# A change to a kernel

A Trainium2 kernel in Tile. Each change is traced through the code before it is run; then its result is given, and at the end why.

## The inputs

From the reference program:

~~~python
D_MODEL = 1024
BATCH = 1
SEQ = 512
DEPTH = 2
N_A = DEPTH // 2
N_B = DEPTH - N_A
GLA_HEADS = 4
GLA_QK = D_MODEL // 2
GLA_V = D_MODEL
GLA_HEAD_K = GLA_QK // GLA_HEADS
GLA_HEAD_V = GLA_V // GLA_HEADS
GATE_RANK = 16
GATE_TAU = 16.0
GLA_CHUNK = 64
GLA_IN = 2 * GLA_QK + 2 * GLA_V + GATE_RANK
SB_HEADS = 16
SB_HEAD_DIM = D_MODEL // SB_HEADS
BLOCK_Q = 128
D_FF = 4 * D_MODEL
DEEPNORM_ALPHA = (2.0 * DEPTH) ** 0.25
DEEPNORM_BETA = (8.0 * DEPTH) ** -0.25
LN_EPS = 1e-5
RMS_EPS = 1e-6
kernel_name = "yoco_gla_stickbreaking_deepnorm"
_drawn_inputs = setup_inputs
def setup_inputs(seed: int = 0) -> dict:
    key = jax.random.key(seed)
    ks = jax.random.split(key, 16)
    nrm = lambda k, shape, s: jax.random.normal(k, shape, jnp.float32) * s
    return {
        "x": nrm(ks[0], (BATCH, SEQ, D_MODEL), 1.0),
        "gla_w_in": nrm(ks[1], (N_A, D_MODEL, GLA_IN), D_MODEL ** -0.5),
        "gla_w_a2": nrm(ks[2], (N_A, GATE_RANK, GLA_QK), GATE_RANK ** -0.5),
        "gla_b_a": nrm(ks[3], (N_A, GLA_QK), 0.1),
        "gla_norm_g": 1.0 + nrm(ks[4], (N_A, GLA_HEAD_V), 0.02),
        "gla_w_o": nrm(ks[5], (N_A, GLA_V, D_MODEL), GLA_V ** -0.5 * DEEPNORM_BETA),
        "kv_w": nrm(ks[6], (D_MODEL, 2 * D_MODEL), D_MODEL ** -0.5),
        "sb_w_q": nrm(ks[7], (N_B, D_MODEL, D_MODEL), D_MODEL ** -0.5),
        "sb_w_o": nrm(ks[8], (N_B, D_MODEL, D_MODEL), D_MODEL ** -0.5 * DEEPNORM_BETA),
        "mlp_w_up": nrm(ks[9], (DEPTH, D_MODEL, D_FF), D_MODEL ** -0.5),
        "mlp_w_down": nrm(ks[10], (DEPTH, D_FF, D_MODEL), D_FF ** -0.5 * DEEPNORM_BETA),
        "ln_g": 1.0 + nrm(ks[11], (DEPTH, 2, D_MODEL), 0.02),
        "ln_b": nrm(ks[12], (DEPTH, 2, D_MODEL), 0.02),
    }
def setup_inputs(seed=0):
    import zlib
    import numpy as np
    out = dict(_drawn_inputs(seed))
    spreads = {}
    factors = {'gla_b_a': 6.289, 'gla_norm_g': 8.0}
    for name, (base, spread) in spreads.items():
        noise = np.random.default_rng([zlib.crc32(name.encode()), seed]).standard_normal(out[name].shape)
        drawn = base * np.exp(spread * noise) if base else spread * noise
        out[name] = __import__('jax').numpy.asarray(drawn.astype(out[name].dtype))
    for name, factor in factors.items():
        out[name] = (out[name] * factor).astype(out[name].dtype)
    return out
~~~

## The kernel

This version passes the check below. Lines that stand in the diff are not repeated here, as marked.

~~~python
import math
from contextlib import ExitStack
import concourse.bass as bass
import concourse.tile as tile
from concourse import mybir
from concourse._compat import with_exitstack
F32 = mybir.dt.float32
F32R = mybir.dt.float32r
I32 = mybir.dt.int32
AF = mybir.ActivationFunctionType
ALU = mybir.AluOpType
P = 128
S = 512
D = 1024
NT = S // P
NK = D // P
DFF = 4096
QK = 512
HV = 256
GH = 4
RANK = 16
CH = 64
SBH = 16
DH = 64
# ... lines 25 to 31 stand in the diff
                gla_w_o, kv_w, sb_w_q, sb_w_o, mlp_w_up, mlp_w_down, ln_g, ln_b, out):
    nc = tc.nc
    x2 = x[0]
    out2 = out[0]
    w_in = gla_w_in[0]
    const = ctx.enter_context(tc.tile_pool(name="const", bufs=1))
    big = ctx.enter_context(tc.tile_pool(name="big", bufs=1))
    wts = ctx.enter_context(tc.tile_pool(name="wts", bufs=1))
    psp = ctx.enter_context(tc.tile_pool(name="psp", bufs=8, space=bass.MemoryType.PSUM))
    uid = [0]
    def nm(s):
        uid[0] += 1
        return f"{s}{uid[0]}"
    def bank():
        return psp.tile([P, 512], F32, tag="b", name=nm("ps"))
    def row_tile():
# ... lines 48 to 61 stand in the diff
    def pieces_512(w, r0, nkt, c0):
        got = []
        for kp in range(nkt // 2):
            hi, lo = split_piece(
                w[r0 + 256 * kp:r0 + 256 * kp + 256, c0:c0 + 512].rearrange("(a p) c -> p a c", p=P), 2)
            got += [(hi[:, 0, :], lo[:, 0, :]), (hi[:, 1, :], lo[:, 1, :])]
        return got
    def piece_128(w, c0):
        hi, lo = split_piece(w[:, c0:c0 + 128].rearrange("(a p) c -> p a c", p=P), 8)
        return [(hi[:, k, :], lo[:, k, :]) for k in range(8)]
    def mm3(ps, a, b, first, last):
# ... lines 73 to 133 stand in the diff
            nc.vector.scalar_tensor_tensor(ht[:, c], ht[:, c], mv[:, 0:1], g[:, c], op0=ALU.subtract, op1=ALU.mult)
# ... lines 135 to 324 stand in the diff
            sq = Split(1)
            for f in range(4):
# ... lines 327 to 475 stand in the diff
def kernel(**inputs):
    import numpy as _np
    import concourse.bacc as _bacc
    import concourse.tile as _tile
    from concourse import mybir as _mybir
    from concourse.bass_utils import run_bass_kernel_spmd as _run
    nc = _bacc.Bacc("TRN2", target_bir_lowering=False, num_devices=1)
    arrays, args = {}, []
    for name in _INS:
        a = _np.ascontiguousarray(inputs[name])
        arrays[f"in_{name}_dram"] = a
        args.append(nc.dram_tensor(f"in_{name}_dram", a.shape, _mybir.dt.from_np(a.dtype), kind="ExternalInput").ap())
    for i, (shape, dtype) in enumerate(_OUTS):
        dt = _mybir.dt.from_np(_np.dtype(dtype))
        args.append(nc.dram_tensor(f"out_{i}_dram", shape, dt, kind="ExternalOutput").ap())
    with _tile.TileContext(nc) as tc:
        yoco_kernel(tc, *args)
    r = _run(nc, [arrays], core_ids=[0])
    got = tuple(r.results[0][f"out_{i}_dram"] for i in range(len(_OUTS)))
    return got[0]
~~~

## The check

Each version is built for the chip and then run in the instruction-level simulator with its race detector on. The run must end, and the outputs must be finite and agree with the reference within bounds. A version can fail by a data race, a semaphore race, a deadlock, NaN or inf, wrong values, a read of memory that it has not written, or a refusal by the build. The simulator fills memory that was never written with NaN and refuses most reads of bytes that still belong to an earlier tile. Tile gives a tile its slot at its first write; tiles of one tag take their slots in the order in which the code first writes them, while other ready work may be reordered; a deadlock over slots is found when the kernel is built. The race detector takes semaphore waits and drains, with what follows from them, as order. Queue order serves between TensorE's matmuls and transposes, except in the row-tile case below; on another engine it does not order a compute instruction's write after an earlier compute instruction's read, whatever the distance. It also counts as data races, when nothing orders them, two engines on one PSUM bank and 32-partition quadrant, reads included; two matmuls from different row tiles of one tiling mode into one bank and quadrant; and two Pool instructions in which different Q7 cores both read or both write the same 16 partitions, the cores being counted from each operand's start partition. A wait on an engine's compute instruction covers its earlier compute instructions. Most reads of SBUF or PSUM bytes last written under another tensor's name are refused, padding included.

## Change 1, to the kernel above

~~~diff
--- before.py
+++ after.py
@@ -25,7 +25,6 @@
 ALPHA = 4.0 ** 0.25
 LN_EPS = 1e-5
 RMS_EPS = 1e-6
-BIG = 3.0e38
 ECAP = 2.0 ** 60
 @with_exitstack
 def yoco_kernel(ctx: ExitStack, tc: tile.TileContext, x, gla_w_in, gla_w_a2, gla_b_a, gla_norm_g,
@@ -48,14 +47,12 @@
         return big.tile([P, D], F32, tag="h", bufs=4, name=nm("h"))
     def unit(dtype):
         return big.tile([P, 4, 512], dtype, tag="T", bufs=8, name=nm("T"))
-    def work():
-        return wts.tile([P, 512], F32, tag="w2", bufs=6, name=nm("w"))
     def split_piece(src, a):
-        raw = wts.tile([P, 1024], F32, tag="raw", bufs=5, name=nm("raw"))
+        raw = wts.tile([P, 1024], F32, tag="raw", bufs=3, name=nm("raw"))
         nc.sync.dma_start(out=raw.rearrange("p (a b) -> p a b", a=a), in_=src)
-        hi = wts.tile([P, 1024], F32R, tag="hi", bufs=7, name=nm("hi"))
+        hi = wts.tile([P, 1024], F32R, tag="hi", bufs=6, name=nm("hi"))
         nc.scalar.activation(hi, raw, AF.Copy)
-        lo = wts.tile([P, 1024], F32R, tag="lo", bufs=7, name=nm("lo"))
+        lo = wts.tile([P, 1024], F32R, tag="lo", bufs=6, name=nm("lo"))
         nc.vector.tensor_tensor(lo, raw, hi.bitcast(F32), op=ALU.subtract)
         v = lambda w: w.rearrange("p (a b) -> p a b", a=a)
         return v(hi), v(lo)
@@ -73,61 +70,60 @@
         nc.tensor.matmul(ps, lhsT=a[0], rhs=b[0], start=first, stop=False)
         nc.tensor.matmul(ps, lhsT=a[0], rhs=b[1], start=False, stop=False)
         nc.tensor.matmul(ps, lhsT=a[1], rhs=b[0], start=False, stop=last)
+    def put(hi, lo, ps):
+        nc.scalar.activation(hi, ps, AF.Copy)
+        nc.vector.tensor_tensor(lo, ps, hi.bitcast(F32), op=ALU.subtract)
     class Split:
         def __init__(self, n=2):
-            self.hi = [unit(F32R) for _ in range(n)]
-            self.lo = [unit(F32R) for _ in range(n)]
+            self.hi, self.lo = [], []
+            for _ in range(n):
+                self.grow()
+        def grow(self):
+            self.hi.append(unit(F32R))
+            self.lo.append(unit(F32R))
         def k(self, kt, c0=0, cn=512):
             u, i = divmod(kt, 4)
             return self.hi[u][:, i, c0:c0 + cn], self.lo[u][:, i, c0:c0 + cn]
-        def put(self, u, i0, ni, c0, cn, ps):
-            hi = self.hi[u][:, i0:i0 + ni, c0:c0 + cn]
-            lo = self.lo[u][:, i0:i0 + ni, c0:c0 + cn]
-            nc.scalar.activation(hi, ps, AF.Copy)
-            nc.vector.tensor_tensor(lo, ps, hi.bitcast(F32), op=ALU.subtract)
     def transpose_into(sp, u, t, src):
         ps = bank()
         for i in range(4):
             nc.tensor.transpose(out=ps[:, 128 * i:128 * i + 128], in_=src[:, 128 * i:128 * i + 128], identity=ident)
-        sp.put(u, 0, 4, 128 * t, 128, ps.rearrange("p (a b) -> p a b", a=4))
+        c = slice(128 * t, 128 * t + 128)
+        put(sp.hi[u][:, :, c], sp.lo[u][:, :, c], ps.rearrange("p (a b) -> p a b", a=4))
     nc.scalar.preload_act_table_set("natural_log_exp_and_others")
-    def tri(name, dtype, val, fill, pattern, op, mult, base=0):
-        t = const.tile([P, P], dtype, name=name)
+    def tri(pool, name, dtype, val, fill, pattern, op, mult, base=0):
+        t = pool.tile([P, P], dtype, name=name)
         nc.gpsimd.memset(t, val)
         nc.gpsimd.affine_select(out=t, in_=t, pattern=pattern, compare_op=op, fill=fill, base=base,
                                 channel_multiplier=mult)
         return t
-    ident = tri("ident", F32, 0.0, 1.0, [[-1, P]], ALU.not_equal, 1)
-    ucum = tri("ucum", F32, -1.0 / 16.0, 0.0, [[1, P]], ALU.is_ge, -1)
-    nc.gpsimd.affine_select(out=ucum[:, CH:P], in_=ucum[:, CH:P], pattern=[[0, P - CH]], compare_op=ALU.is_ge,
-                            fill=0.0, base=-CH, channel_multiplier=1)
-    amask = tri("amask", I32, 1, 0.0, [[1, P]], ALU.is_ge, -1)
-    ntri = tri("ntri", F32, -1.0, 0.0, [[-1, P]], ALU.is_ge, 1)
-    nones = const.tile([P, CH], F32, name="nones")
-    nc.gpsimd.memset(nones, -1.0)
-    smask = tri("smask", F32, BIG, 0.0, [[1, P]], ALU.is_gt, -1)
-    mhalf = const.tile([P, 8], F32, name="mhalf")
+    ident = tri(const, "ident", F32, 0.0, 1.0, [[-1, P]], ALU.not_equal, 1)
+    mhalf = const.tile([P, GH * NT], F32, name="mhalf")
     nc.gpsimd.memset(mhalf, -0.5)
-    onerow = const.tile([32, 1], F32, name="onerow")
-    nc.gpsimd.memset(onerow, 0.0)
-    nc.gpsimd.affine_select(out=onerow, in_=onerow, pattern=[[0, 1]], compare_op=ALU.not_equal, fill=1.0,
-                            base=-RANK, channel_multiplier=1)
     def lnvec(l, i):
         g = const.tile([P, D], F32, tag="lng", name=nm("lng"))
         b = const.tile([P, D], F32, tag="lnb", name=nm("lnb"))
         nc.sync.dma_start(out=g, in_=ln_g[l, i].partition_broadcast(P))
         nc.sync.dma_start(out=b, in_=ln_b[l, i].partition_broadcast(P))
         return g, b
+    def small(n, tag):
+        return const.tile([P, n], F32, tag=tag, bufs=3, name=nm(tag))
+    def add_residual(ht, n, ps, first):
+        c = slice(512 * n, 512 * n + 512)
+        if first:
+            nc.vector.scalar_tensor_tensor(ht[:, c], ht[:, c], ALPHA, ps, op0=ALU.mult, op1=ALU.add)
+        else:
+            nc.vector.tensor_tensor(ht[:, c], ps, ht[:, c], op=ALU.add)
     def layer_norm(ht, vec):
         g, b = vec
-        st = const.tile([P, 2, 6], F32, tag="bst", bufs=2, name=nm("bst"))
+        st = const.tile([P, 2, 6], F32, tag="bst", bufs=3, name=nm("bst"))
         for n in range(2):
             nc.vector.bn_stats(out=st[:, n, :], in_=ht[:, 512 * n:512 * n + 512])
-        mv = const.tile([P, 2], F32, tag="mv", bufs=2, name=nm("mv"))
+        mv = small(2, "mv")
         nc.vector.bn_aggr(out=mv, in_=st)
-        ve = const.tile([P, 1], F32, tag="ve", bufs=2, name=nm("ve"))
+        ve = small(1, "ve")
         nc.vector.tensor_scalar(ve, mv[:, 1:2], LN_EPS, None, op0=ALU.add)
-        rs = const.tile([P, 1], F32, tag="rs", bufs=2, name=nm("rs"))
+        rs = small(1, "rs")
         nc.gpsimd.tensor_tensor(rs, ve, mhalf[:, 0:1], op=ALU.pow)
         for n in range(2):
             c = slice(512 * n, 512 * n + 512)
@@ -135,190 +131,234 @@
         for n in range(2):
             c = slice(512 * n, 512 * n + 512)
             nc.vector.scalar_tensor_tensor(ht[:, c], ht[:, c], rs, b[:, c], op0=ALU.mult, op1=ALU.add)
-    def add_residual(ht, n, ps, first):
-        c = slice(512 * n, 512 * n + 512)
-        if first:
-            nc.vector.scalar_tensor_tensor(ht[:, c], ht[:, c], ALPHA, ps, op0=ALU.mult, op1=ALU.add)
-        else:
-            nc.vector.tensor_tensor(ht[:, c], ps, ht[:, c], op=ALU.add)
+    def finish(mm, vec, hs, sp):
+        def turn(t):
+            for u in range(2):
+                transpose_into(sp, u, t, hs[t][:, 512 * u:512 * u + 512])
+        for t in range(NT):
+            mm(t)
+            layer_norm(hs[t], vec)
+            if t in (1, 2):
+                turn(t - 1)
+        return [lambda: turn(2), lambda: turn(3)]
+    def rows(sp, t, pcs, ks):
+        ps = bank()
+        for i, k in enumerate(ks):
+            mm3(ps, sp.k(k, 128 * t, 128), pcs[i], i == 0, i == len(ks) - 1)
+        return ps
+    def cols(sp, pcs):
+        ps = bank()
+        for k in range(8):
+            mm3(ps, pcs[k], sp.k(k), k == 0, k == 7)
+        return ps
+    K8 = range(8)
     gl = tc.tile_pool(name="gla", bufs=1, reuse_waits="tile")
     glp = gl.__enter__()
-    def g2(dtype=F32):
-        return glp.tile([P, 512], dtype, tag="g2", bufs=7, name=nm("g"))
+    amask = tri(glp, "amask", I32, 1, 0.0, [[1, P]], ALU.is_ge, -1)
+    onerow = glp.tile([CH, 1], F32, name="onerow")
+    nc.gpsimd.memset(onerow, 0.0)
+    nc.gpsimd.affine_select(out=onerow, in_=onerow, pattern=[[0, 1]], compare_op=ALU.not_equal, fill=1.0,
+                            base=-RANK, channel_multiplier=1)
+    def g2():
+        return glp.tile([P, 512], F32, tag="g2", bufs=14, name=nm("g"))
     xs = [row_tile() for _ in range(NT)]
     for t in range(NT):
-        nc.sync.dma_start(out=xs[t], in_=x2[128 * t:128 * t + 128, :])
+        for n in range(2):
+            nc.sync.dma_start(out=xs[t][:, 512 * n:512 * n + 512],
+                              in_=x2[128 * t:128 * t + 128, 512 * n:512 * n + 512])
     xT = Split()
     for t in range(NT):
         for u in range(2):
             transpose_into(xT, u, t, xs[t][:, 512 * u:512 * u + 512])
-    def proj_rows(sp, w, c0, evac, by_token, nkt=8, r0=0):
-        pcs = pieces_512(w, r0, nkt, c0)
-        k0 = r0 // 128
-        if by_token:
-            for t in range(NT):
-                ps = bank()
-                for k in range(nkt):
-                    mm3(ps, sp.k(k0 + k, 128 * t, 128), pcs[k], k == 0, k == nkt - 1)
-                evac(t, ps)
-        else:
-            pss = [bank() for _ in range(NT)]
-            for k in range(nkt):
-                for t in range(NT):
-                    mm3(pss[t], sp.k(k0 + k, 128 * t, 128), pcs[k], k == 0, k == nkt - 1)
-            for t in range(NT):
-                evac(t, pss[t])
     v0, v1 = unit(F32), unit(F32)
-    proj_rows(xT, w_in, 2 * QK, lambda t, ps: nc.scalar.activation(v0[:, t, :], ps, AF.Copy), False)
+    gmask = glp.tile([P, S], F32, name="gmask")
+    nc.gpsimd.memset(gmask, 1.0)
+    nc.gpsimd.memset(gmask.rearrange("p (c i) -> p c i", i=CH)[:, :, 0:1], 0.0)
     wa_raw = glp.tile([P, 8, RANK], F32, name="wa_raw")
     nc.sync.dma_start(out=wa_raw, in_=w_in[:, 2 * QK + 2 * D:].rearrange("(a p) c -> p a c", p=P))
-    wa = unit(F32R)
-    nc.vector.memset(wa.bitcast(F32), 0.0)
-    wa = wa.rearrange("p (s a) (b c) -> p s (a b) c", s=2, c=P)
-    wa_hi, wa_lo = wa[:, 0], wa[:, 1]
-    nc.scalar.activation(wa_hi[:, :, :RANK], wa_raw, AF.Copy)
-    nc.vector.tensor_tensor(wa_lo[:, :, :RANK], wa_raw, wa_hi[:, :, :RANK].bitcast(F32), op=ALU.subtract)
-    a2 = glp.tile([32, QK], F32, name="a2")
+    wa = glp.tile([P, 8, P], F32R, name="wa")
+    nc.gpsimd.memset(wa.bitcast(F32), 0.0)
+    nc.scalar.activation(wa[:, :, 0:RANK], wa_raw, AF.Copy)
+    nc.vector.tensor_tensor(wa[:, :, 32:32 + RANK], wa_raw, wa[:, :, 0:RANK].bitcast(F32), op=ALU.subtract)
+    a2 = glp.tile([CH, QK], F32, name="a2")
     nc.gpsimd.memset(a2, 0.0)
     nc.sync.dma_start(out=a2[:RANK, :], in_=gla_w_a2[0])
     nc.sync.dma_start(out=a2[RANK:RANK + 1, :], in_=gla_b_a[0:1, :])
+    nc.sync.dma_start(out=a2[32:32 + RANK, :], in_=gla_w_a2[0])
     normg = glp.tile([P, HV], F32, name="normg")
     nc.sync.dma_start(out=normg, in_=gla_norm_g[0].partition_broadcast(P))
+    pcs = pieces_512(w_in, 0, 8, 2 * QK)
+    for t in range(NT):
+        ps = rows(xT, t, pcs, K8)
+        nc.scalar.activation(v0[:, t, :], ps, AF.Copy)
     ps = bank()
     for k in range(8):
-        mm3(ps, (wa_hi[:, k, :], wa_lo[:, k, :]), xT.k(k), k == 0, k == 7)
-    a1 = glp.tile([32, S], F32, name="a1")
-    nc.scalar.activation(a1, ps[:32, :], AF.Identity, bias=onerow)
-    sp = unit(F32)
-    for t in range(NT):
+        xh, xl = xT.k(k)
+        nc.tensor.matmul(ps, lhsT=wa[:, k, :], rhs=xh, start=(k == 0), stop=False)
+        nc.tensor.matmul(ps, lhsT=wa[:, k, :], rhs=xl, start=False, stop=(k == 7))
+    a1 = glp.tile([CH, S], F32, name="a1")
+    nc.scalar.activation(a1, ps[:CH, :], AF.Identity, bias=onerow)
+    pcs = pieces_512(w_in, 0, 8, 2 * QK + 512)
+    cs = unit(F32)
+    for h in range(GH):
+        ps = rows(xT, h, pcs, K8)
+        nc.scalar.activation(v1[:, h, :], ps, AF.Copy)
         ps = bank()
-        nc.tensor.matmul(ps, lhsT=a1[:, 128 * t:128 * t + 128], rhs=a2, start=True, stop=True)
-        e = sp[:, t, :]
+        nc.tensor.matmul(ps, lhsT=a2[:, 128 * h:128 * h + 128], rhs=a1, start=True, stop=True)
+        e = g2()
         nc.scalar.activation(e, ps, AF.Exp, scale=-1.0)
         nc.vector.tensor_scalar(e, e, ECAP, None, op0=ALU.min)
         nc.scalar.activation(e, e, AF.Ln, bias=1.0)
         nc.vector.scalar_tensor_tensor(e, ps, -1.0, e, op0=ALU.mult, op1=ALU.max)
-    proj_rows(xT, w_in, 2 * QK + 512, lambda t, ps: nc.scalar.activation(v1[:, t, :], ps, AF.Copy), False)
+        nc.vector.tensor_tensor_scan(cs[:, h, :], gmask, e, 0.0, op0=ALU.mult, op1=ALU.add)
     os_ = [row_tile() for _ in range(NT)]
     ss = glp.tile([P, GH, NT], F32, name="ss")
     rstd = glp.tile([P, GH, NT], F32, name="rstd")
-    for h in range(GH):
-        bps = bank()
-        for t in range(NT):
-            nc.tensor.matmul(bps[:, 128 * t:128 * t + 128], lhsT=sp[:, t, 128 * h:128 * h + 128], rhs=ucum,
-                             start=True, stop=True)
-        b4 = bps.rearrange("p (c i) -> p c i", i=CH)
-        e1, e2, e3 = g2(), g2(), g2()
-        nc.scalar.activation(e1, bps, AF.Exp)
-        nc.scalar.activation(e2, bps, AF.Exp, scale=-1.0)
-        bl = glp.tile([P, 8, 1], F32, tag="bl", bufs=2, name=nm("bl"))
-        nc.vector.tensor_copy(out=bl, in_=b4[:, :, CH - 1:CH])
-        nc.vector.tensor_tensor(e3.rearrange("p (c i) -> p c i", i=CH), bl.broadcast_to([P, 8, CH]), b4,
-                                op=ALU.subtract)
-        nc.scalar.activation(e3, e3, AF.Exp)
-        dec = glp.tile([P, NT, 2], F32, tag="dec", bufs=2, name=nm("dec"))
-        nc.scalar.activation(dec.rearrange("p a (b o) -> p (a b) o", o=1), bl, AF.Exp)
-        dec2 = glp.tile([P, NT, 1], F32, tag="dec2", bufs=2, name=nm("dec2"))
-        nc.vector.tensor_tensor(dec2, dec[:, :, 0:1], dec[:, :, 1:2], op=ALU.mult)
-        fq = glp.tile([P, NT, 2, 1], F32, tag="fq", bufs=2, name=nm("fq"))
-        fk = glp.tile([P, NT, 2, 1], F32, tag="fk", bufs=2, name=nm("fk"))
-        nc.gpsimd.memset(fq, 1.0)
-        nc.gpsimd.memset(fk, 1.0)
-        nc.vector.tensor_copy(out=fq[:, :, 1, :], in_=dec[:, :, 0:1])
-        nc.vector.tensor_copy(out=fk[:, :, 0, :], in_=dec[:, :, 1:2])
-        ps = bank()
-        pcs = piece_128(w_in, QK + 128 * h)
-        for k in range(8):
-            mm3(ps, pcs[k], xT.k(k), k == 0, k == 7)
-        kd, ke, k2 = e2, e3, work()
-        nc.vector.tensor_tensor(kd, ps, e2, op=ALU.mult)
-        nc.vector.tensor_tensor(ke, ps, e3, op=ALU.mult)
-        c4 = lambda a: a.rearrange("p (t c i) -> p t c i", c=2, i=CH)
-        nc.vector.tensor_tensor(c4(k2), c4(ke), fk.broadcast_to([P, NT, 2, CH]), op=ALU.mult)
-        ps = bank()
-        pcs = piece_128(w_in, 128 * h)
-        for k in range(8):
-            mm3(ps, pcs[k], xT.k(k), k == 0, k == 7)
-        qd, q2 = e1, work()
-        nc.vector.scalar_tensor_tensor(qd, ps, 128.0 ** -0.5, e1, op0=ALU.mult, op1=ALU.mult)
-        nc.vector.tensor_tensor(c4(q2), c4(qd), fq.broadcast_to([P, NT, 2, CH]), op=ALU.mult)
-        aps = bank()
-        for t in range(NT):
-            c = slice(128 * t, 128 * t + 128)
-            nc.tensor.matmul(aps[:, c], lhsT=kd[:, c], rhs=qd[:, c], start=True, stop=True)
-            nc.tensor.matmul(aps[0:CH, 128 * t + CH:128 * t + 128], lhsT=ke[:, 128 * t:128 * t + CH],
-                             rhs=qd[:, 128 * t + CH:128 * t + 128], start=True, stop=True)
-        att = work()
-        nc.gpsimd.memset(att, 0.0)
-        nc.vector.copy_predicated(att.rearrange("p (t c) -> p t c", t=NT),
-                                  amask.unsqueeze(1).broadcast_to([P, NT, P]),
-                                  aps.rearrange("p (t c) -> p t c", t=NT))
-        kps = bank()
-        for t in range(NT - 1):
-            c = slice(128 * t, 128 * t + 128)
-            nc.tensor.transpose(out=kps[:, c], in_=k2[:, c], identity=ident)
-        kr = work()
-        nc.scalar.activation(kr[:, :384], kps[:, :384], AF.Copy)
-        vh, vc = (v0, v1)[h // 2], 256 * (h % 2)
-        st = None
-        for t in range(NT):
-            ops = bank()[:, :HV]
-            nc.tensor.matmul(ops, lhsT=att[:, 128 * t:128 * t + 128], rhs=vh[:, t, vc:vc + HV], start=True,
-                             stop=(t == 0))
-            if t > 0:
-                nc.tensor.matmul(ops, lhsT=q2[:, 128 * t:128 * t + 128], rhs=st, start=False, stop=True)
-            junk = glp.tile([P, HV], F32, tag="junk", bufs=2, name=nm("junk"))
-            nc.scalar.activation(junk, ops, AF.Square, accum_out=ss[:, h, t:t + 1])
-            nc.vector.tensor_tensor(os_[t][:, HV * h:HV * h + HV], ops, normg, op=ALU.mult)
-            if t < NT - 1:
+    c4 = lambda a: a.rearrange("p (t c i) -> p t c i", c=2, i=CH)
+    class Head:
+        def __init__(self, h):
+            self.h = h
+        def decays(self):
+            h = self.h
+            b = cs[:, h, :]
+            b3 = b.rearrange("p (c i) -> p c i", i=CH)
+            last = b3[:, :, CH - 1:CH]
+            self.e1, self.e2, self.e3 = g2(), g2(), g2()
+            nc.vector.tensor_tensor(self.e3.rearrange("p (c i) -> p c i", i=CH), b3,
+                                    last.broadcast_to([P, 8, CH]), op=ALU.subtract)
+            nc.scalar.activation(self.e2, b, AF.Exp, scale=1.0 / 16.0)
+            nc.scalar.activation(self.e3, self.e3, AF.Exp, scale=1.0 / 16.0)
+            nc.scalar.activation(self.e1, b, AF.Exp, scale=-1.0 / 16.0)
+            dec = glp.tile([P, NT, 2], F32, tag="dec", bufs=2, name=nm("dec"))
+            nc.scalar.activation(dec.rearrange("p a (b o) -> p (a b) o", o=1), last, AF.Exp, scale=-1.0 / 16.0)
+            self.dec2 = glp.tile([P, NT, 1], F32, tag="dec2", bufs=2, name=nm("dec2"))
+            nc.vector.tensor_tensor(self.dec2, dec[:, :, 0:1], dec[:, :, 1:2], op=ALU.mult)
+            self.fq = glp.tile([P, NT, 2, 1], F32, tag="fq", bufs=2, name=nm("fq"))
+            self.fk = glp.tile([P, NT, 2, 1], F32, tag="fk", bufs=2, name=nm("fk"))
+            nc.gpsimd.memset(self.fq, 1.0)
+            nc.gpsimd.memset(self.fk, 1.0)
+            nc.gpsimd.tensor_copy(out=self.fq[:, :, 1, :], in_=dec[:, :, 0:1])
+            nc.gpsimd.tensor_copy(out=self.fk[:, :, 0, :], in_=dec[:, :, 1:2])
+        def keys(self):
+            ps = cols(xT, piece_128(w_in, QK + 128 * self.h))
+            self.kd, self.ke, self.k2 = self.e2, self.e3, g2()
+            nc.vector.tensor_tensor(self.ke, ps, self.e3, op=ALU.mult)
+            nc.vector.tensor_tensor(self.kd, ps, self.e2, op=ALU.mult)
+            nc.vector.tensor_tensor(c4(self.k2), c4(self.ke), self.fk.broadcast_to([P, NT, 2, CH]), op=ALU.mult)
+        def queries(self):
+            ps = cols(xT, piece_128(w_in, 128 * self.h))
+            self.qd, self.q2 = self.e1, g2()
+            nc.vector.scalar_tensor_tensor(self.qd, ps, 128.0 ** -0.5, self.e1, op0=ALU.mult, op1=ALU.mult)
+            nc.vector.tensor_tensor(c4(self.q2), c4(self.qd), self.fq.broadcast_to([P, NT, 2, CH]), op=ALU.mult)
+        def scores(self):
+            kd, qd, ke = self.kd, self.qd, self.ke
+            kps = bank()
+            for t in range(NT - 1):
+                c = slice(128 * t, 128 * t + 128)
+                nc.tensor.transpose(out=kps[:, c], in_=self.k2[:, c], identity=ident)
+            self.kr = g2()
+            nc.scalar.activation(self.kr[:, :384], kps[:, :384], AF.Copy)
+            aps = bank()
+            for t in range(NT):
+                c = slice(128 * t, 128 * t + 128)
+                nc.tensor.matmul(aps[:, c], lhsT=kd[:, c], rhs=qd[:, c], start=True, stop=True)
+                nc.tensor.matmul(aps[0:CH, 128 * t + CH:128 * t + 128], lhsT=ke[:, 128 * t:128 * t + CH],
+                                 rhs=qd[:, 128 * t + CH:128 * t + 128], start=True, stop=True)
+            self.att = g2()
+            nc.gpsimd.memset(self.att, 0.0)
+            nc.vector.copy_predicated(self.att.rearrange("p (t c) -> p t c", t=NT),
+                                      amask.unsqueeze(1).broadcast_to([P, NT, P]),
+                                      aps.rearrange("p (t c) -> p t c", t=NT))
+        def outputs(self):
+            h = self.h
+            vh, vc = (v0, v1)[h // 2], 256 * (h % 2)
+            v = lambda t: vh[:, t, vc:vc + HV]
+            sts = [None]
+            for t in range(NT - 1):
                 ups = bank()[:, :HV]
-                nc.tensor.matmul(ups, lhsT=kr[:, 128 * t:128 * t + 128], rhs=vh[:, t, vc:vc + HV], start=True,
-                                 stop=True)
-                st2 = glp.tile([P, HV], F32, tag="state", bufs=3, name=nm("state"))
-                if st is None:
-                    nc.vector.tensor_copy(out=st2, in_=ups)
+                nc.tensor.matmul(ups, lhsT=self.kr[:, 128 * t:128 * t + 128], rhs=v(t), start=True, stop=True)
+                st = glp.tile([P, HV], F32, tag="state", bufs=4, name=nm("state"))
+                if t == 0:
+                    nc.vector.tensor_copy(out=st, in_=ups)
                 else:
-                    nc.vector.scalar_tensor_tensor(st2, st, dec2[:, t, :], ups, op0=ALU.mult, op1=ALU.add)
-                st = st2
-        nc.vector.tensor_scalar(ss[:, h, :], ss[:, h, :], 1.0 / HV, RMS_EPS, op0=ALU.mult, op1=ALU.add)
-        nc.gpsimd.tensor_tensor(rstd[:, h, :], ss[:, h, :], mhalf[:, :NT], op=ALU.pow)
-    onT = Split()
-    for n in range(2):
-        def gate(t, ps, n=n):
-            sg = g2()
-            nc.scalar.activation(sg, ps, AF.Silu)
-            for j in range(2):
-                h = 2 * n + j
-                c = slice(HV * h, HV * h + HV)
-                nc.vector.scalar_tensor_tensor(os_[t][:, c], os_[t][:, c], rstd[:, h, t:t + 1],
-                                               sg[:, HV * j:HV * j + HV], op0=ALU.mult, op1=ALU.mult)
-            transpose_into(onT, n, t, os_[t][:, 512 * n:512 * n + 512])
-        proj_rows(xT, w_in, 2 * QK + D + 512 * n, gate, n == 1)
-    tc.keep_in_program_order(nc.scalar.preload_act_table_set("natural_log_exp_and_others"))
+                    nc.vector.scalar_tensor_tensor(st, sts[t], self.dec2[:, t, :], ups, op0=ALU.mult, op1=ALU.add)
+                sts.append(st)
+            for t in range(NT):
+                c = slice(128 * t, 128 * t + 128)
+                ops = bank()[:, :HV]
+                nc.tensor.matmul(ops, lhsT=self.att[:, c], rhs=v(t), start=True, stop=(t == 0))
+                if t > 0:
+                    nc.tensor.matmul(ops, lhsT=self.q2[:, c], rhs=sts[t], start=False, stop=True)
+                junk = glp.tile([P, HV], F32, tag="junk", bufs=2, name=nm("junk"))
+                nc.scalar.activation(junk, ops, AF.Square, accum_out=ss[:, h, t:t + 1])
+                nc.vector.tensor_tensor(os_[t][:, HV * h:HV * h + HV], ops, normg, op=ALU.mult)
+            nc.vector.tensor_scalar(ss[:, h, :], ss[:, h, :], 1.0 / HV, RMS_EPS, op0=ALU.mult, op1=ALU.add)
+            nc.gpsimd.tensor_tensor(rstd[:, h, :], ss[:, h, :], mhalf[:, :NT], op=ALU.pow)
+    heads = [Head(h) for h in range(GH)]
+    heads[0].decays()
+    heads[0].keys()
+    heads[0].queries()
+    for h in range(1, GH):
+        heads[h].decays()
+        heads[h].keys()
+        heads[h - 1].scores()
+        heads[h].queries()
+        heads[h - 1].outputs()
+    onT = Split(0)
+    def gate(t, n, pcs):
+        ps = rows(xT, t, pcs, K8)
+        sg = g2()
+        nc.scalar.activation(sg, ps, AF.Silu)
+        for j in range(2):
+            h = 2 * n + j
+            c = slice(HV * h, HV * h + HV)
+            nc.vector.scalar_tensor_tensor(os_[t][:, c], os_[t][:, c], rstd[:, h, t:t + 1],
+                                           sg[:, HV * j:HV * j + HV], op0=ALU.mult, op1=ALU.mult)
+    def turn_gated(t, n):
+        transpose_into(onT, n, t, os_[t][:, 512 * n:512 * n + 512])
+    pcs = pieces_512(w_in, 0, 8, 2 * QK + D)
+    heads[3].scores()
+    onT.grow()
+    gate(0, 0, pcs)
+    heads[3].outputs()
+    for t in (1, 2, 3):
+        gate(t, 0, pcs)
+        turn_gated(t - 1, 0)
+    pcs = pieces_512(w_in, 0, 8, 2 * QK + D + 512)
+    onT.grow()
+    gate(0, 1, pcs)
+    turn_gated(3, 0)
+    for t in (1, 2, 3):
+        gate(t, 1, pcs)
+        turn_gated(t - 1, 1)
+    tc.keep_in_program_order(nc.scalar.preload_act_table_set("sigmoid_and_others"))
     hs = [row_tile() for _ in range(NT)]
     for t in range(NT):
         nc.sync.dma_start(out=hs[t], in_=x2[128 * t:128 * t + 128, :])
     vec = lnvec(0, 0)
-    proj_rows(onT, gla_w_o[0], 0, lambda t, ps: add_residual(hs[t], 0, ps, True), False)
+    pcs = pieces_512(gla_w_o[0], 0, 8, 0)
+    for t in range(NT):
+        add_residual(hs[t], 0, rows(onT, t, pcs, K8), True)
+        if t == 0:
+            turn_gated(3, 1)
     hT = Split()
-    def finish(n, vec, sp):
-        def f(t, ps):
-            add_residual(hs[t], n, ps, True)
-            norm_and_transpose(t, vec, sp)
-        return f
-    def norm_and_transpose(t, vec, sp):
-        layer_norm(hs[t], vec)
-        for u in range(2):
-            transpose_into(sp, u, t, hs[t][:, 512 * u:512 * u + 512])
-    proj_rows(onT, gla_w_o[0], 512, finish(1, vec, hT), True)
+    pcs = pieces_512(gla_w_o[0], 0, 8, 512)
+    late = finish(lambda t: add_residual(hs[t], 1, rows(onT, t, pcs, K8), True), vec, hs, hT)
     gl.__exit__(None, None, None)
-    def mlp(l, hT, done):
-        NG = DFF // 512
+    NG = DFF // 512
+    def mlp(l, hT, late, done):
+        ml = tc.tile_pool(name=nm("mlp"), bufs=1, reuse_waits="tile")
+        mlp_ = ml.__enter__()
+        def work():
+            return mlp_.tile([P, 512], F32, tag="w2", bufs=6, name=nm("w"))
         def up(g):
             pcs = pieces_512(mlp_w_up[l], 0, 8, 512 * g)
             pss = [bank() for _ in range(4)]
             for c0, cn in ((0, 256), (256, 256)) if g == 0 else ((0, 512),):
                 for k in range(8):
+                    if g == 0 and c0 == 0 and k == 6:
+                        for f in late:
+                            f()
                     for f in range(4):
                         mm3(pss[f][:, c0:c0 + cn], tuple(w[:, 128 * f:128 * f + 128] for w in pcs[k]),
                             hT.k(k, c0, cn), k == 0, k == 7)
@@ -327,149 +367,165 @@
                 r, s2 = work(), work()
                 nc.scalar.activation(r, pss[f], AF.Relu)
                 nc.vector.tensor_tensor(s2, pss[f], r, op=ALU.mult)
-                sq.put(0, f, 1, 0, 512, s2.unsqueeze(1))
+                put(sq.hi[0][:, f, :], sq.lo[0][:, f, :], s2)
             return sq
         def down(g, sq):
             pcs = [pieces_512(mlp_w_down[l], 512 * g, 4, 512 * n) for n in range(2)]
-            last = g == NG - 1
-            order = [(t, n) for t in range(NT) for n in range(2)] if last else \
-                [(t, n) for n in range(2) for t in range(NT)]
-            for t, n in order:
-                ps = bank()
-                for k in range(4):
-                    mm3(ps, sq.k(k, 128 * t, 128), pcs[n][k], k == 0, k == 3)
-                add_residual(hs[t], n, ps, g == 0)
-                if last and n == 1:
-                    done(t)
+            def mm(t, n):
+                add_residual(hs[t], n, rows(sq, t, pcs[n], range(4)), g == 0)
+            if g < NG - 1:
+                for n in range(2):
+                    for t in range(NT):
+                        mm(t, n)
+                return None
+            def both(t):
+                mm(t, 0)
+                mm(t, 1)
+            return done(both)
         sqs = [up(0)]
         for g in range(NG):
             if g + 1 < NG:
                 sqs.append(up(g + 1))
-            down(g, sqs[g])
+            got = down(g, sqs[g])
+        ml.__exit__(None, None, None)
+        return got
     vec = lnvec(0, 1)
-    h1T = hT
-    nxt = []
-    def done0(t):
-        if not nxt:
-            nxt.append(Split())
-        norm_and_transpose(t, vec, nxt[0])
-    mlp(0, h1T, done0)
-    h2T = nxt[0]
+    h2T = Split(0)
+    def done0(mm):
+        h2T.grow()
+        h2T.grow()
+        return finish(mm, vec, hs, h2T)
+    late = mlp(0, hT, late, done0)
     sbx = tc.tile_pool(name="sb", bufs=1, reuse_waits="tile")
     sbp = sbx.__enter__()
-    vs = [unit(F32), None]
-    proj_rows(h2T, kv_w, D, lambda t, ps: nc.scalar.activation(vs[0][:, t, :], ps, AF.Copy), True)
-    def proj_cols(w, c0, scale):
-        pcs = piece_128(w, c0)
-        ps = bank()
-        for k in range(8):
-            mm3(ps, pcs[k], h2T.k(k), k == 0, k == 7)
-        o = work()
-        nc.scalar.activation(o, ps, AF.Copy, scale=scale)
-        return o
-    def kq(p):
-        return proj_cols(kv_w, 128 * p, 1.0), proj_cols(sb_w_q[0], 128 * p, DH ** -0.5)
-    SEG = {0: (0, 0, 512), 1: (1, 0, 384), 3: (1, 384, 128), 2: (2, 0, 256)}
-    def attend(p, kT, qT, oT):
-        ws = []
-        for a in range(2):
-            r = slice(64 * a, 64 * a + 64)
-            z = [bank() for _ in range(3)]
-            nt = sbp.tile([P, 1280], F32, tag="nt", bufs=2, name=nm("nt"))
-            wt = sbp.tile([P, 1280], F32, tag="wt", bufs=3, name=nm("wt"))
-            ws.append(wt)
-            def zc(i, c0=0, m=None):
-                b, f, n = SEG[i]
-                q = slice(0, P) if m is None else slice(64 * m, 64 * m + 64)
-                return z[b][q, f + c0:f + n]
-            def sc(tl, i, c0=0):
-                b, f, n = SEG[i]
-                return tl[:, 512 * b + f + c0:512 * b + f + n]
-            for i in (0, 1, 3, 2):
-                for m in range(2):
-                    nc.tensor.matmul(zc(i, 0, m), lhsT=kT[r, 128 * i + 64 * m:128 * i + 64 * m + 64],
-                                     rhs=qT[r, 128 * i:512], start=(i != 3), stop=False, skip_group_check=True)
-            def masked(tl, b):
-                seg = tl[:, 512 * b:512 * b + (256 if b == 2 else 512)]
-                if b == 1:
-                    v = bass.AP(seg.tensor, seg.offset, [list(seg.ap[0]), [384, 2], [1, 128]])
-                    m = smask.unsqueeze(1).broadcast_to([P, 2, P])
-                else:
-                    v, m = seg[:, 0:128], smask
-                nc.vector.tensor_tensor(v, v, m, op=ALU.min)
-            for b in range(3):
-                n = 256 if b == 2 else 512
-                seg = nt[:, 512 * b:512 * b + n]
-                nc.scalar.activation(seg, z[b][:, :n], AF.Exp)
-                nc.vector.tensor_scalar(seg, seg, ECAP, None, op0=ALU.min)
-                nc.scalar.activation(seg, seg, AF.Ln, bias=1.0)
-                nc.vector.tensor_tensor(seg, z[b][:, :n], seg, op=ALU.max)
-                masked(nt, b)
-            for i in (3, 2, 1, 0):
-                for m in range(2):
-                    nc.tensor.matmul(zc(i, 0, m), lhsT=ntri[:, 64 * m:64 * m + 64], rhs=sc(nt, i), start=False,
-                                     stop=(i == 3), skip_group_check=True)
-            nc.vector.tensor_tensor(sc(nt, 2, 128), sc(nt, 2, 128), sc(nt, 3), op=ALU.add)
-            nc.vector.tensor_tensor(sc(nt, 1, 128), sc(nt, 1, 128), sc(nt, 2), op=ALU.add)
-            for i in (2, 1, 0):
-                for m in range(2):
-                    nc.tensor.matmul(zc(i, 128, m), lhsT=nones, rhs=sc(nt, i + 1), start=False, stop=True,
+    low = sbp.tile([P, 5 * P], F32, name="low")
+    nc.gpsimd.memset(low, 0.0)
+    for c0 in (0, P):
+        nc.gpsimd.affine_select(out=low[:, c0:c0 + P], in_=low[:, c0:c0 + P], pattern=[[1, P]],
+                                compare_op=ALU.is_gt, fill=-1.0e30, base=-(P - 1), channel_multiplier=1)
+    lows = (low[:, P:5 * P].rearrange("p (a b) -> p a b", a=2), low[:, 0:4 * P].rearrange("p (a b) -> p a b", a=2),
+            low[:, P:3 * P].unsqueeze(1).broadcast_to([P, 2, 2 * P]))
+    begin = sbp.tile([P, 6 * P], F32, name="begin")
+    nc.gpsimd.memset(begin, 0.0)
+    nc.gpsimd.memset(begin[:, 256:257], 1.0)
+    begins = (begin[:, 256:768], begin[:, 128:640], begin[:, 0:512])
+    vs = [unit(F32), unit(F32)]
+    for n in range(2):
+        pcs = pieces_512(kv_w, 0, 8, D + 512 * n)
+        for t in range(NT):
+            nc.scalar.activation(vs[n][:, t, :], rows(h2T, t, pcs, K8), AF.Copy)
+            if n == 0 and t < 2:
+                late[t]()
+    A0, A1 = slice(0, DH), slice(DH, P)
+    HALVES = ((A0, A1), (A1, A0))
+    class Pair:
+        def __init__(self, p):
+            self.p = p
+        def keys(self):
+            ps = cols(h2T, piece_128(kv_w, P * self.p))
+            self.kh = sbp.tile([P, 2, S], F32R, tag="kh", bufs=2, name=nm("kh"))
+            self.kl = sbp.tile([P, S], F32R, tag="kl", bufs=2, name=nm("kl"))
+            for a, (own, other) in enumerate(HALVES):
+                nc.scalar.activation(self.kh[own, a, :], ps[own, :], AF.Copy)
+                nc.vector.tensor_tensor(self.kl[own, :], ps[own, :], self.kh[own, a, :].bitcast(F32), op=ALU.subtract)
+                nc.scalar.activation(self.kh[other, a, :], ps[own, :], AF.Copy)
+        def queries(self):
+            ps = cols(h2T, piece_128(sb_w_q[0], P * self.p))
+            self.qs = sbp.tile([P, 2, S], F32R, tag="qs", bufs=2, name=nm("qs"))
+            for a, (own, other) in enumerate(HALVES):
+                nc.scalar.activation(self.qs[own, a, :], ps[own, :], AF.Copy, scale=DH ** -0.5)
+                nc.vector.scalar_tensor_tensor(self.qs[other, a, :], ps[own, :], DH ** -0.5,
+                                               self.qs[own, a, :].bitcast(F32), op0=ALU.mult, op1=ALU.subtract)
+        def weights(self):
+            self.ws = []
+            for kind, segs in ((0, ((0, 3, 0),)), (1, ((0, 2, 0), (0, 0, 384))), (0, ((1, 3, 0),)),
+                               (1, ((1, 2, 0), (1, 0, 384))), (2, ((0, 1, 0), (1, 1, 256)))):
+                z = bank()
+                for a, i, f in segs:
+                    own = HALVES[a][0]
+                    n = P * (i + 1)
+                    q = self.qs[:, a, P * i:P * i + P]
+                    nc.tensor.matmul(z[:, f:f + n], lhsT=q, rhs=self.kh[:, a, 0:n], start=True, stop=False)
+                    nc.tensor.matmul(z[:, f:f + n], lhsT=q[own], rhs=self.kl[own, 0:n], start=False, stop=True)
+                r = sbp.tile([P, S + 1], F32, tag="r", bufs=3, name=nm("r"))
+                sg = sbp.tile([P, S], F32, tag="sg", bufs=2, name=nm("sg"))
+                w = sbp.tile([P, S], F32, tag="w", bufs=5, name=nm("w"))
+                nc.gpsimd.memset(r[:, 0:1], 1.0)
+                rb = r[:, 1:S + 1]
+                two = lambda v: v.rearrange("p (a b) -> p a b", a=2)
+                nc.vector.tensor_tensor(two(rb), two(z[:, ::-1]), lows[kind], op=ALU.add)
+                nc.scalar.activation(sg, rb, AF.Sigmoid)
+                nc.scalar.activation(rb, rb, AF.Sigmoid, scale=-1.0)
+                nc.vector.tensor_tensor_scan(rb, rb, begins[kind], 1.0, op0=ALU.mult, op1=ALU.max)
+                nc.vector.tensor_tensor(w, sg[:, ::-1], r[:, 0:S][:, ::-1], op=ALU.mult)
+                self.ws.append((segs, w))
+        def turn(self):
+            self.wt = [sbp.tile([P, 13 * P], F32, tag="wt", bufs=2, name=nm("wt")) for _ in range(2)]
+            for segs, w in self.ws:
+                ps = bank()
+                for b in range(4):
+                    nc.tensor.transpose(out=ps[:, P * b:P * b + P], in_=w[:, P * b:P * b + P], identity=ident)
+                for a, i, f in segs:
+                    wt = self.wt[a]
+                    base = wt[:, P * i:P * i + P]
+                    to = bass.AP(base.tensor, base.offset, [list(base.ap[0]), [3 * P, i + 1], [1, P]])
+                    nc.scalar.activation(to, ps[:, f:f + P * (i + 1)].rearrange("p (a b) -> p a b", b=P), AF.Copy)
+        def outputs(self, hi, lo):
+            ops = bank()
+            for j in range(NT):
+                n = P * (NT - j)
+                for a in range(2):
+                    hd = 2 * self.p + a
+                    nc.tensor.matmul(ops[HALVES[a][0], P * j:512],
+                                     lhsT=vs[hd // 8][:, j, DH * (hd % 8):DH * (hd % 8) + DH],
+                                     rhs=self.wt[a][:, 512 * j:512 * j + n], start=(j == 0), stop=(j == NT - 1),
                                      skip_group_check=True)
-            for b in (2, 1, 0):
-                n = 256 if b == 2 else 512
-                nc.scalar.activation(wt[:, 512 * b:512 * b + n], z[b][:, :n], AF.Exp)
-                masked(wt, b)
-        ops = bank()
-        for j in range(NT):
-            b, f, n = SEG[j]
-            for a in range(2):
-                hd = 2 * p + a
-                nc.tensor.matmul(ops[64 * a:64 * a + 64, 128 * j:512],
-                                 lhsT=vs[hd // 8][:, j, DH * (hd % 8):DH * (hd % 8) + DH],
-                                 rhs=ws[a][:, 512 * b + f:512 * b + f + n], start=(j == 0), stop=(j == NT - 1),
-                                 skip_group_check=True)
-        oT.put(p // 4, p % 4, 1, 0, 512, ops.unsqueeze(1))
-    class Halves(Split):
-        def __init__(self):
-            self.hi, self.lo = [], []
-        def grow(self):
-            self.hi.append(unit(F32R))
-            self.lo.append(unit(F32R))
-    oT = Halves()
-    oT.grow()
-    kqs = {0: kq(0), 1: kq(1)}
-    for p in range(4):
-        attend(p, *kqs.pop(p), oT)
-        if p + 2 < 8:
-            kqs[p + 2] = kq(p + 2)
-        if p == 1:
-            vs[1] = unit(F32)
-            proj_rows(h2T, kv_w, D + 512, lambda t, ps: nc.scalar.activation(vs[1][:, t, :], ps, AF.Copy), True)
+            put(hi, lo, ops)
+    NP = SBH // 2
+    pairs = [Pair(p) for p in range(NP)]
+    oA = Split(1)
+    parts = [(oA.hi[0][:, i, :], oA.lo[0][:, i, :]) for i in range(4)]
     vec = lnvec(1, 0)
-    oT.grow()
-    for p in range(4, 8):
-        attend(p, *kqs.pop(p), oT)
-        if p + 2 < 8:
-            kqs[p + 2] = kq(p + 2)
-    for n in range(2):
-        proj_rows(oT, sb_w_o[0], 512 * n, lambda t, ps, n=n: add_residual(hs[t], n, ps, True), True, 4, 0)
+    pairs[0].keys()
+    pairs[0].queries()
+    pairs[0].weights()
+    for p in range(NP):
+        if p + 1 < NP:
+            pairs[p + 1].keys()
+            pairs[p + 1].queries()
+        else:
+            for n in range(2):
+                pcs = pieces_512(sb_w_o[0], 0, 4, 512 * n)
+                for t in range(NT):
+                    add_residual(hs[t], n, rows(oA, t, pcs, range(4)), True)
+        pairs[p].turn()
+        if p + 1 < NP:
+            pairs[p + 1].weights()
+        if p in (4, 6):
+            u = unit(F32R)
+            parts += [(u[:, i, :], u[:, 2 + i, :]) for i in range(2)]
+        pairs[p].outputs(*parts[p])
     pcs = [pieces_512(sb_w_o[0], 512, 4, 512 * n) for n in range(2)]
     h3T = Split()
-    for t in range(NT):
+    def part2(t):
+        c = slice(P * t, P * t + P)
+        pss = [bank(), bank()]
+        for k in range(4):
+            for n in range(2):
+                mm3(pss[n], tuple(o[:, c] for o in parts[4 + k]), pcs[n][k], k == 0, k == 3)
         for n in range(2):
-            ps = bank()
-            for k in range(4):
-                mm3(ps, oT.k(4 + k, 128 * t, 128), pcs[n][k], k == 0, k == 3)
-            add_residual(hs[t], n, ps, False)
-        norm_and_transpose(t, vec, h3T)
+            add_residual(hs[t], n, pss[n], False)
+    late = finish(part2, vec, hs, h3T)
     sbx.__exit__(None, None, None)
     vec2 = lnvec(1, 1)
-    def done1(t):
-        layer_norm(hs[t], vec2)
-        for n in range(2):
-            nc.sync.dma_start(out=out2[128 * t:128 * t + 128, 512 * n:512 * n + 512],
-                              in_=hs[t][:, 512 * n:512 * n + 512])
-    mlp(1, h3T, done1)
+    def done1(mm):
+        for t in range(NT):
+            mm(t)
+            layer_norm(hs[t], vec2)
+            for n in range(2):
+                nc.sync.dma_start(out=out2[128 * t:128 * t + 128, 512 * n:512 * n + 512],
+                                  in_=hs[t][:, 512 * n:512 * n + 512])
+    mlp(1, h3T, late, done1)
 _INS = ['x', 'gla_w_in', 'gla_w_a2', 'gla_b_a', 'gla_norm_g', 'gla_w_o', 'kv_w', 'sb_w_q', 'sb_w_o',
         'mlp_w_up', 'mlp_w_down', 'ln_g', 'ln_b']
 _OUTS = [((1, 512, 1024), 'float32')]
~~~

### Trace

1. Hunks in order.
- H1: drops `BIG`.
- H2: `work` leaves `wts`; tags `raw` 5→3, `hi` and `lo` 7→6.
- H3: free `put`, `Split.grow`, `tri(pool,...)`; `mhalf` widens to 16; `bst`, `mv`, `ve`, `rs` get 3 slots.
- H4: `finish` defers two transposes into `late`; `rows` and `cols`; `g2` 7→14; gate through packed `wa`, 64-row `a1`/`a2` and a scan into `cs`; class `Head`; `late` called inside `up(0)`; per-layer `mlp` pool.
- H5: `down` through `rows`; attention rewritten as `Pair` (tags `kh`, `kl`, `qs`, `r`, `sg`, `w`, `wt`); `parts`, `part2`, `done1`.

2. Tags `hi` and `lo`, 6 slots each. `pieces_512(w, r0, nkt, c0)` makes `nkt // 2` tiles of each tag. With `nkt=8` that is 4 live tiles, which fit. In `down`, `pcs = [pieces_512(..., 4, 512 * n) for n in range(2)]` gives 2+2 = 4. `part2` also holds 4, and `piece_128` holds 1. Can more than 6 be needed at once? In GLA, the gate pieces (4) are written before `heads[3].scores()`. The next `pieces_512` needs slots whose readers, the `gate(t, 0, ..)` matmuls, come earlier in the code. Each `raw` is released by its own Copy and subtract. No cycle forms.

3. Tag `T`, 8 slots, in first-write order. `xT` takes 4, then `v0`, `v1`, `cs`: 7. `onT.hi[0]` is the eighth, at `turn_gated(0, 0)`. `onT.lo[0]` needs a release. `cs` was last read in `heads[3].decays()`, and `v0`, `v1` in the earlier `outputs()` calls, so slots are free. `onT.hi[1]` and `onT.lo[1]` take two more. `hT` (4) follows the last `xT` read in `gate(3, 1)`.
In the MLP, `hT` holds 4, with `sq(g)` and `sq(g+1)` at 2+2, after `onT` is released. `h2T` is first written in `down(7)`, when `hT` is finished and `sq7` holds 2.
In attention, `h2T` 4 + `vs` 2 + `oA` 2 = 8. The unit at `p == 4` is written in `pairs[4].outputs`. `vs[0]` serves `hd // 8 == 0`, last in `pairs[3].outputs`, so its slot is free. The unit at `p == 6` is written in `pairs[6].outputs`. `h2T` was last read in `pairs[7].queries()`, called earlier in trip 6. The count holds.

4. `turn_gated(3, 1)` against tag `h`, 4 slots. `hs[t]` needs the slots of `os_`. `os_[0..2]` are released by `turn_gated(0..2, 1)`. `os_[3]` is released by `turn_gated(3, 1)`, traced after `add_residual(hs[0], ...)`. `rows(onT, 0, ..)` reads columns 0:128 only, written by `turn_gated(0, n)`. The DMA into `hs[3]` waits for that slot, and the `lnvec` and `gla_w_o` piece DMAs follow it in the code on the same `nc.sync` queue. `rows(onT, 0)` needs those pieces, while the transpose that frees `os_[3]` depends on neither by data. Other ready work may be reordered, so the data dependencies hold no cycle. The place stays tight.

5. `late` after `gl.__exit__`. `finish` runs `turn(0)` at t=1 and `turn(1)` at t=2, writing `hT` columns 0:256. In `up(0)`, the pass `c0=0, cn=256` reads `hT.k(k, 0, 256)`, which is written. At `k == 6` the calls `turn(2)` and `turn(3)` write 256:512 before the pass `c0=256`. They take fresh banks while `pss` holds 4 of 8. The second pass's `start` clears the bank's bits after the first group has ended, and the data stays. `hs[2]` and `hs[3]` are read before `down(0)` rewrites them.

6. `late` in attention. For n=0, t=0 reads `h2T` columns 0:128, then `late[0]` writes tile 2. At t=1, `late[1]` writes tile 3. Trips t=2 and t=3 read after those writes.

7. Gate. `wa` is zeroed, with hi in columns 0:16 and lo in 32:48. `ps` rows 0:16 hold hi·x and rows 32:48 hold lo·x. `onerow` sets row 16 to 1. `a2` has `w_a2` in rows 0:16 and 32:48, the bias in row 16, and zero elsewhere, so the sum over 64 rows is the full gate. The output is `[channel, token]`. `e` is softplus(-g). `gmask` is 0 at each multiple of 64, so the scan restarts per chunk. `e1 = exp(-cs/16)`, `e2 = exp(cs/16)` and `e3 = exp((cs-last)/16)` equal the old exp(b), exp(-b) and exp(bl-b) with b = -cs/16. A bias near -2.5 gives softplus near 3, so `cs/16` stays near 12 and is finite.

8. Tag `g2`, 14 slots. A head uses e1, e2, e3, k2, q2, kr, att = 7, and two heads overlap at most. `state` has 3 live tiles in 4 slots. `dec2` of head h-1 is read in `outputs` before `decays` of head h+1.

9. Split operands in `Pair`. `kh[:, a]` holds k_hi on both halves. `qs[:, a]` holds q_hi on `own` and q_lo on `other`. The first matmul gives (q_hi+q_lo)·k_hi and the second adds q_hi·k_lo. The writes to `other` start at partition 0 or 64. `kl`'s subtract and the `scalar_tensor_tensor` have one SBUF tensor input, at the same start as `ps[own]`.

10. Segments and masks. Kind 0: i=3, n=512; reversed column c is key 511-c, and the diagonal block is c<128 with local key 127-c. `low` keeps 0 where p+c-127>0, that is key<p, and fills -1e30 otherwise: strict causality. `lows[0]` starts at column 128, so it is masked on 0:128 only. Kind 1: reversed 0:128 is i=0 and 128:256 is the diagonal of i=2, and `low[:, 0:512]` masks both. Kind 2: masks at 0 and 256. `begins` puts the 1 at column 0, 128 and 256 for the three kinds.
The scan is max(rb·state, begin). At a restart column, local key 127 is always masked, so rb=1 and the reset to 1 is exact. `w[c] = sg[c]·r[c]` with `r[0]=1` is the exclusive product. At a restart `r` holds the earlier segment's product, but `sg` is 0 there.

11. `wt`. Block j of query tile i lands at 128i+384j = 512j+128(i-j), the largest start being 1536, inside 1664. `outputs` reads `512j : 512j+128(4-j)`, exactly the blocks i=j..3, all written in `turn`. `w` has 5 tiles in 5 slots, freed by `turn` before the next `weights`.

12. The two matmuls into `z[:, f:f + n]`. The first has `lhsT=q` on 128 rows. The second has `lhsT=q[own]`, 64 rows from partition 0 or 64, with 128 output partitions. The Trainium skill, "PSUM — Partial Sum Buffer", states that different row tiles of one tiling mode must not write one bank and quadrant together. Within a segment the modes differ: 128 rows against 64. Kinds 0 and 1 use one head per bank, so the 64-row matmuls share one row tile.
Kind 2 is `((0, 1, 0), (1, 1, 256))` on one `z = bank()`. The second matmul (a=0) uses rows 0:64 into columns 0:256. The fourth (a=1) uses rows 64:128 into columns 256:512. Both write all four quadrants of the same bank, in the same 64-row mode, from different row tiles. Is anything but queue order between them? The third matmul is another TensorE instruction and adds no wait. The operands `qs`, `kh` and `kl` come from `keys` and `queries`, not from a reader of `z`. The reader `two(z[:, ::-1])` comes after the fourth. The two column ranges are disjoint, and Tile adds no wait between matmuls of two row tiles that write one tile. Nothing orders the pair.

13. Remaining. `ops` in `outputs` uses 128-row operands on disjoint quadrants. `parts[4+k]` pairs `u[:, i]` with `u[:, 2+i]`, written by `put`. Space: `big` is 16+128 KiB, `wts` 60, `const` about 9. The `gla` pool needs about 28 for `g2` plus 18. That sums to 259 KiB with `T` counted wrongly: a unit is 4·512·4 B = 8 KiB, so `T` is 64 and `big` is 80. The totals are about 195 KiB with `gla` and 191 KiB with `sb`, under 208.

14. Weighing. Slots, space, masks and first reads close. The ordering of step 4 is a possible build deadlock only. The row-tile pair of step 12 arises in `pairs[0].weights()` on every schedule. The forecast is a data race on the kind-2 bank.

Verdict before the run: it fails with a data race (chance of passing: 22 in 100).

### Result

The version failed with a data race.

~~~text
PsumBankConflict: PSUM bank conflict (core 0): PE WRITE(ps787_4685) and the earlier PE WRITE(ps787_4685) both use PSUM bank 1, partitions 0-31, and nothing orders them: the earlier instruction is PE instruction #2886 and engine PE is only synchronized with PE instructions through #2874. PSUM collision: two Tensor Engine matmuls from different row tiles (stationary operands at SBUF partitions 0 and 64, tiling mode 64x128) write the same PSUM bank quadrant (partitions 0-127 and 0-127) without ordering. The PE array runs different row tiles of one tiling mode concurrently; on trn2 this is NRT error 1004 (PSUM_COLLISION) at 4 or more fp32 columns per matmul and silently wrong sums at 1-2 columns.
Prior Instruction I-4687 :  PE Matmult out=[dt.float32@ps787_4685_set:[[512, 128], [1, 256]]] in=[dt.float32r@kl765_4590_set:[[512, 64], [1, 256]], dt.float32r@qs770_4628_set+128:[[1024, 64], [1, 128]]] start_tensor_calc=False stop_tensor_calc=True tile_size=(64, 128) tile_position=(0, 0) 
Current Instruction I-4689 :  PE Matmult out=[dt.float32@ps787_4685_set+256:[[512, 128], [1, 256]]] in=[dt.float32r@kl765_4590_set+32768:[[512, 64], [1, 256]], dt.float32r@qs770_4628_set+66176:[[1024, 64], [1, 128]]] start_tensor_calc=False stop_tensor_calc=True tile_size=(64, 128) tile_position=(64, 0)  update:S[PE_49]+=4
~~~

## Trying a fix

Step 12 already found it. `ps787_4685` is the kind 2 `z`: I-4687 writes columns 0:256 at tile_position (0, 0), and I-4689 writes columns 256:512 at (64, 0), both in mode 64x128. Each head needs its own bank; zero-padding `kl` to 128 rows would cost 4 KiB of nearly full SBUF.

~~~diff
--- before.py
+++ after.py
@@ -441,6 +441,7 @@
             for kind, segs in ((0, ((0, 3, 0),)), (1, ((0, 2, 0), (0, 0, 384))), (0, ((1, 3, 0),)),
                                (1, ((1, 2, 0), (1, 0, 384))), (2, ((0, 1, 0), (1, 1, 256)))):
-                z = bank()
+                zs = [bank() for _ in range(2 if kind == 2 else 1)]
                 for a, i, f in segs:
+                    z = zs[a % len(zs)]
                     own = HALVES[a][0]
                     n = P * (i + 1)
@@ -454,5 +455,11 @@
                 rb = r[:, 1:S + 1]
                 two = lambda v: v.rearrange("p (a b) -> p a b", a=2)
-                nc.vector.tensor_tensor(two(rb), two(z[:, ::-1]), lows[kind], op=ALU.add)
+                if kind == 2:
+                    for a, i, f in segs:
+                        n = P * (i + 1)
+                        nc.vector.tensor_tensor(rb[:, S - f - n:S - f], zs[a][:, f:f + n][:, ::-1],
+                                                low[:, P:3 * P], op=ALU.add)
+                else:
+                    nc.vector.tensor_tensor(two(rb), two(zs[0][:, ::-1]), lows[kind], op=ALU.add)
                 nc.scalar.activation(sg, rb, AF.Sigmoid)
                 nc.scalar.activation(rb, rb, AF.Sigmoid, scale=-1.0)
~~~

The two heads of kind 2 then write two live banks, and kinds 0 and 1 keep one row tile of the 64-row mode per bank. Head 0 fills `rb` 256:512 and head 1 fills 0:256, as the reversed read did. SBUF is unchanged; one more of the 8 banks is held until its add, and that add waits on no later bank. The remaining risk is a later fault in attention or the second MLP, which the run had not reached. Chance of passing: 83 in 100.

The patched version passed the check.

The pass confirms that a bank per head removes the collision in kind 2, and that `rb` is still filled rightly; it was not run on a chip. This cures the fault. It gives up one spare PSUM bank and one joined add, and leaves `lows[2]` unread. "Each head needs its own bank" is too strong: a wait between the two 64-row matmuls would also order them. No second fault showed.

## Why change 1 failed

The deciding rule stands in the Trainium skill, "PSUM — Partial Sum Buffer": different row tiles may not use one bank at once, and software must order them. From 4 fp32 columns per matmul it gives error 1004 where two such matmuls overlap; whether these two would on a chip was not run. Before the change, `z` was taken inside `for a in range(2)`, so each bank saw one row tile of the 64-row mode.

The trace in hindsight. Step 12 decided it. Step 3 holds: `v1` is last read in `heads[3].outputs()`, which the code calls before `turn_gated(0, 0)`, and `cs` and `v0` are done earlier. Step 7's "stays near 12" is not shown: -2.5 is about four standard deviations of the bias, softplus there is 2.58 and not 3, so the bias alone gives 64·2.58/16, about 10.3, and the x-dependent gate term was left out. Step 13's "259 KiB" was corrected there to 195. Its "191 KiB with `sb`" is false: the `sb` tiles take about 58.6 KiB (`low` 2.5, `begin` 3, `kh` 8, `kl` 4, `qs` 8, `r` 6.1, `sg` 4, `w` 10, `wt` 13), so with 80, 60 and 9 the sum is about 207.6, only just under 208. The doubt of step 4 is settled: the build found no deadlock, and the patched version keeps those lines.

To carry over. When a change lets matmuls share a PSUM bank, as with two heads here, list for each the start partition and row count of its operands and the quadrants of its output. Two of one tiling mode from different row tiles that write one bank and quadrant can collide even on disjoint columns, so there each row tile needs its own PSUM tile, or a wait or an explicit drain between them.
